# A change to a kernel

A Trainium2 kernel in raw Bass. Each change is traced through the code before it is run; then its result is given, and at the end why.

## The inputs

From the reference program:

~~~python
D_MODEL = 1024
BATCH = 1
SEQ = 1024
DEPTH = 2
DEC_BATCH = 8
DEC_SEQ = 1
PAST_LEN = 8192
PAGE_SIZE = 128
N_EVEN = (DEPTH + 1) // 2
N_ODD = DEPTH // 2
S5_WIDTH = D_MODEL // 2
S5_GROUP = 16
S5_GROUPS = S5_WIDTH // S5_GROUP
S5_STATE = 64
MLA_HEADS = 16
MLA_NOPE = 64
MLA_ROPE = 32
MLA_V = 64
MLA_Q_LORA = 384
MLA_KV_LORA = 256
MLA_THETA = 10000.0
MLA_SCALE = 1.0 / math.sqrt(MLA_NOPE + MLA_ROPE)
SWA_HEADS = 16
SWA_KV_HEADS = 4
SWA_HD = 64
SWA_GQ = SWA_HEADS // SWA_KV_HEADS
WINDOW = 128
ROT_DIM = SWA_HD // 4
ROPE_THETA = 500000.0
SWA_SCALE = 1.0 / math.sqrt(SWA_HD)
D_FF = 2816
CONV_W = 3
EPS = 1e-6
NEG = -1e30
Q_BLOCK = 128
EVEN_IN = S5_WIDTH + MLA_Q_LORA + MLA_KV_LORA + MLA_ROPE
EVEN_MIX = S5_WIDTH + MLA_HEADS * MLA_V
ODD_IN = (SWA_HEADS + 2 * SWA_KV_HEADS) * SWA_HD
ODD_MIX = SWA_HEADS * SWA_HD
kernel_name = 'hybrid_s5_mla_swa_convffn_step'
~~~

The reference program's inputs, by name, type and shape:

~~~text
x_prompt: float32 [1, 1024, 1024]
x_sample: float32 [8, 1, 1024]
page_table: int32 [8, 64]
state_s5_re: float32 [1, 8, 32, 64]
state_s5_im: float32 [1, 8, 32, 64]
cache_mla_ckv: float32 [1, 640, 128, 256]
cache_mla_krope: float32 [1, 640, 128, 32]
cache_swa_k: float32 [1, 8, 128, 4, 64]
cache_swa_v: float32 [1, 8, 128, 4, 64]
state_ffn_conv: float32 [2, 8, 2, 2816]
norm_mix: float32 [2, 1024]
norm_ffn: float32 [2, 1024]
final_norm: float32 [1024]
e_w_in: float32 [1, 1024, 1184]
e_s5_lam_re: float32 [1, 32, 64]
e_s5_lam_im: float32 [1, 32, 64]
e_s5_log_dt: float32 [1, 32]
e_s5_b_re: float32 [1, 32, 64, 16]
e_s5_b_im: float32 [1, 32, 64, 16]
e_s5_c_re: float32 [1, 32, 16, 64]
e_s5_c_im: float32 [1, 32, 16, 64]
e_s5_d: float32 [1, 512]
e_s5_w_glu: float32 [1, 512, 512]
e_s5_b_glu: float32 [1, 512]
e_q_norm: float32 [1, 384]
e_w_uq: float32 [1, 384, 16, 96]
e_kv_norm: float32 [1, 256]
e_w_uk: float32 [1, 256, 16, 64]
e_w_uv: float32 [1, 256, 16, 64]
e_w_out: float32 [1, 1536, 1024]
o_w_in: float32 [1, 1024, 1536]
o_sinks: float32 [1, 16]
o_w_out: float32 [1, 1024, 1024]
f_w_gate: float32 [2, 1024, 2816]
f_w_up: float32 [2, 1024, 2816]
f_conv_w: float32 [2, 3, 2816]
f_conv_b: float32 [2, 2816]
f_w_down: float32 [2, 2816, 1024]
~~~

## The kernel

This version passes the check below. Parts that the changes do not touch are left out, as marked.

~~~python
import math
from contextlib import ExitStack
import numpy as np
import concourse.bass as bass
from concourse import mybir
F32 = mybir.dt.float32
F32R = mybir.dt.float32r
I32 = mybir.dt.int32
ALU = mybir.AluOpType
ACT = mybir.ActivationFunctionType
AX = mybir.AxisListType.X
P = 128
D = 1024
KD = D // P
T = 1024
NS = 8
NT = T + NS
TT = NT // 3
QB = T // P
DFF = 2816
KF = DFF // P
# ... lines 22 to 41 left out
    def mark(self, ins):
        self.n = self.n + 1
        self.local += 1
        ins.then_inc(self.sem, 1)
    def settle(self):
        self.eng.wait_ge(self.sem, self.n)
    def link(self, ins):
        self.mark(ins)
        self.settle()
# ... lines 51 to 53 left out
    def leave(self, count, per):
        assert self.local == per, (self.local, per)
        self.n = self.base + count * per
class Slabs:
    def __init__(self, nc, sb, sem, ones):
        self.nc, self.ones = nc, ones
        self.raw = sb("slab_raw", [P, 2, KD, P])
        self.hi = nc.alloc_sbuf_tensor_at("sb_slab_hi", [P, 2, KD, P], F32R, offset=SLAB_AT)
        self.lo = nc.alloc_sbuf_tensor_at("sb_slab_lo", [P, 2, KD, P], F32R, offset=SLAB_AT + 2 * KD * P * 4)
        self.raw_in = [sem(f"slab_raw_in{s}") for s in range(2)]
        self.hi_done = [sem(f"slab_hi_done{s}") for s in range(2)]
        self.split_done = [sem(f"slab_split_done{s}") for s in range(2)]
        self.mm_done = [sem(f"slab_mm_done{s}") for s in range(2)]
        self.free = [sem(f"slab_tile_free{s}") for s in range(2)]
# ... lines 68 to 73 left out
    def load(self, sp, s, n, kc, src):
        sp.wait_ge(self.split_done[s], n + 1)
        sp.dma_start(self.raw[:, s, 0:kc, :], src).then_inc(self.raw_in[s], 16)
    def split(self, pool, s, n, kc):
        nc, raw = self.nc, self.raw[:, s, 0:kc, :]
        hi = self.hi[:, s, 0:kc, :]
        pool.wait_ge(self.raw_in[s], (n + self.rows) * 16 + 16)
        pool.wait_ge(self.mm_done[s], n + 1)
        one = self.ones[:, 0:1].unsqueeze(2).broadcast_to((P, kc, P))
# ... lines 83 to 86 left out
    def products(self, pe, s, n, kc, x_hi, x_lo, before=()):
        nc, out = self.nc, self.out[:, s]
        pe.wait_ge(self.split_done[s], n + 2)
        pe.wait_ge(self.free[s], n + 1)
        for k in range(kc):
            if k in before:
                before[k]()
            a, b = self.hi[:, s, k, :], self.lo[:, s, k, :]
            for t in range(3):
                cols = slice(t * TT, (t + 1) * TT)
                nc.tensor.matmul(out[:, t, 0:TT], a, x_hi(k)[:, cols], start=k == 0, stop=False)
                nc.tensor.matmul(out[:, t, 0:TT], b, x_hi(k)[:, cols], start=False, stop=False)
                last = nc.tensor.matmul(out[:, t, 0:TT], a, x_lo(k)[:, cols], start=False, stop=k == kc - 1)
        last.then_inc(self.mm_done[s], 1)
def build(nc, A, O):
    with ExitStack() as outer:
# ... lines 103 to 112 left out
        ones = osb("ones", [P, P])
        slabs = Slabs(nc, osb, sem, ones)
# ... lines 115 to 118 left out
        eps = osb("eps", [P, 1])
        rstd = osb("rstd", [P, NT])
# ... lines 121 to 128 left out
        V = nc.vector
# ... lines 130 to 150 left out
        hi, lo = lambda k: h_hi[:, k, :], lambda k: h_lo[:, k, :]
        norm_hi, norm_sq, norm_lo, norm_added, norm_sum, norm_root = (
            sem("norm_" + n) for n in ("hi_done", "sq_done", "lo_done", "added", "sum_done", "root_done"))
        chunk_in = [sem(f"chunk_in{k}") for k in range(KD)]
        def norm_act(act, i, m, x, gain, acc, sq):
            if gain is not None:
                nc.scalar.mul(hi(m), x, gain).then_inc(norm_hi, 1)
            if m >= 2:
                act.wait_ge(norm_added, 7 * i + m - 1)
            nc.scalar.activation(acc if m == 0 else sq, x, ACT.Square).then_inc(norm_sq, 1)
        def norm_dve(dve, i, m, x, gain, acc, sq):
            if gain is not None:
                dve.wait_ge(norm_hi, 8 * (i // 2) + m + 1)
                V.scalar_tensor_tensor(out=lo(m), in0=x, scalar=gain, in1=hi(m).bitcast(F32),
                                       op0=ALU.mult, op1=ALU.subtract).then_inc(norm_lo, 1)
            if m:
                dve.wait_ge(norm_sq, 8 * i + m + 1)
                if m >= 2:
                    dve.wait_ge(norm_added, 7 * i + m - 1)
                V.tensor_tensor(acc, acc, sq, ALU.add).then_inc(norm_added, 1)
# ... lines 171 to 175 left out
        def norm_roots(act, i, dst, width):
            for t in range(3):
                act.wait_ge(norm_sum, 3 * i + t + 1)
                nc.scalar.activation(rstd[:, t * TT:(t + 1) * TT], dst(t), ACT.Sqrt,
                                     scale=1.0 / width, bias=eps[:, 0:1]).then_inc(norm_root, 1)
# ... lines 181 to 210 left out
        with ExitStack() as ctx:
# ... lines 212 to 229 left out
            with nc.Block() as block:
# ... lines 231 to 274 left out
                def _(act):
# ... lines 276 to 300 left out
                    for i, (r, width) in enumerate(((q_r, QL), (kv_r, KVL))):
                        for t in range(3):
                            act.wait_ge(lat_sum, 3 * i + t + 1)
                            nc.scalar.activation(r[:, thirds[t]], tot(t), ACT.Sqrt, scale=1.0 / width,
                                                 bias=eps[:, 0:1]).then_inc(lat_root, 1)
                @block.vector
                def _(dve):
# ... lines 308 to 336 left out
                    def double(j, n0, n1):
# ... lines 338 to 340 left out
                        c0, s0 = tab[:, 0, :, n0:n1], tab[:, 1, :, n0:n1]
# ... lines 342 to 353 left out
                    def scale(i, r, c0, cols, g0):
# ... lines 355 to 443 left out
        with ExitStack() as ctx:
# ... lines 445 to 454 left out
            last, sp_out = few("s5_last", [P, 2, NTILE5]), few("s5_pout", [P, 2, NTILE5])
# ... lines 456 to 468 left out
            with nc.Block() as block:
# ... lines 470 to 595 left out
                def _(dve):
# ... lines 597 to 643 left out
                    c0, c1 = over(czw[:, 0], 4), over(czw[:, 1], 4)
# ... lines 645 to 661 left out
                    for q in range(4):
# ... lines 663 to 672 left out
                        first = ch.n
                        V.tensor_tensor(w[2], tc, si, ALU.mult)
                        ch.mark(V.tensor_tensor(w[3], tsn, sr, ALU.mult))
                        second = ch.n
# ... lines 677 to 723 left out
        with ExitStack() as ctx:
# ... lines 725 to 727 left out
            mm_done, gate_done = sem("glu_mm_done"), sem("glu_gate_done")
# ... lines 729 to 759 left out
        with ExitStack() as ctx:
# ... lines 761 to 791 left out
            with nc.Block() as block:
# ... lines 793 to 894 left out
                def _(act):
                    act.sem_inc(exp_done, 1)
                    act.sem_inc(t_ev, 1)
                    with act.Fori(0, 4) as gi:
# ... lines 899 to 911 left out
                        def exponential(u):
# ... lines 913 to 916 left out
                            nc.scalar.activation(prob[big][:, hh, 0:(qb + 1) * P], score(u), ACT.Exp, scale=MLA_SCALE,
                                                 bias=nmx[:, u % 4:u % 4 + 1],
# ... lines 919 to 1000 left out
        with ExitStack() as ctx:
# ... lines 1002 to 1008 left out
            flat = lambda c0, c1: z[:, c0:c1, :].rearrange("p a t -> p (a t)")
# ... lines 1010 to 1041 left out
            with nc.Block() as block:
# ... lines 1043 to 1151 left out
                def _(dve):
# ... lines 1153 to 1180 left out
                    def maximum(w):
                        n, k = w // NU, slice(w % 2, w % 2 + 1)
                        old = m_all[:, n:n + 1]
# ... lines 1184 to 1246 left out
        GROUPS = (4, 6, 6, 6)
        FIRST = [sum(GROUPS[:q]) for q in range(len(GROUPS))]
        FFN_PAIRS = 4 * len(GROUPS)
        HK, HT, QT = KD // 2, NT // 2, NT // 4
        ffn_small_in, ffn_conv, ffn_tapped, ffn_a, ffn_sum = (
            sem("ffn_" + n) for n in ("small_in", "conv_done", "tap_and_gelu", "a_done", "sum_done"))
        ffn_hi, ffn_lo, ffn_mm, ffn_copied, ffn_left, ffn_out = (
            sem("ffn_" + n) for n in ("w_hi", "w_lo", "product_done", "bank_copied", "bank_left", "a_out"))
        ffn_scaled, ffn_ahi, ffn_alo = sem("ffn_a_scaled"), sem("ffn_a_hi"), sem("ffn_a_lo")
        x_f32, x_hi_done, x_lo_done = sem("x_f32"), sem("x_hi_done"), sem("x_lo_done")
        a_dram = nc.dram_tensor("ffn_a_dram", (2, KF, P, NT), F32).ap()
        X1 = at("ffn_x1", 0, [P, HK, 2, 2, HT], F32R)
        X2 = at("ffn_x2", 8, [P, HK, 5, 2, HT], F32R)
        X1f, X2f = at("ffn_x1_f32", 0, [P, HK, 2, 2, HT]), at("ffn_x2_f32", 8, [P, HK, 5, 2, HT])
        T1f, T3f, T2f, T4f = (lambda k: X1f[:, k, 1, 1, :]), *((lambda k, q=q: X2f[:, k, q, 1, :]) for q in (2, 3, 4))
        B11, T1 = ((lambda k, r, q=q: X1[:, k, q, r, :]) for q in range(2))
        B21, B22, T3, T2, T4 = ((lambda k, r, q=q: X2[:, k, q, r, :]) for q in range(5))
# ... lines 1264 to 1270 stand in the diff
        g_parts = [[at(f"ffn_a{grp}_{r}", slot, [P, gs, NT], F32R) for r, slot in enumerate(G_AT[grp])]
                   for grp, gs in enumerate(GROUPS)]
        g_f32 = [at(f"ffn_a{grp}_f32", G_AT[grp][1], [P, gs, NT]) for grp, gs in enumerate(GROUPS)]
        a_hi, a_lo = g_parts[3]
        HALF = (slice(0, HT), slice(HT, NT))
        g_half = [g[:, 2 + HT * q:2 + HT * q + HT] for q in range(2)]
        u_half, r_half = [u[:, h] for h in HALF], [rstd[:, h] for h in HALF]
        w_gate, w_up = [slabs.raw[:, 0, HK * q:HK * q + HK, :] for q in range(2)], [slabs.raw[:, 1, HK * q:HK * q + HK, :] for q in range(2)]
        W_FROM = (w_gate[0], wt[:, :, :], w_gate[1], wt2[:, :, :], wt[:, :, :], w_up[0], w_up[1])
        W_SLOT = (1, 3, 2, 0, 1, 3, 2)
        w_slot = lambda t, q: t[:, W_SLOT[q] // 2, HK * (W_SLOT[q] % 2):HK * (W_SLOT[q] % 2) + HK, :]
# ... lines 1282 to 1288 stand in the diff
            def __init__(self, layer, f0, ci=0):
                self.layer, self.f0, self.j0, self.ci = layer, f0, layer * KF + f0, ci
            def f(self, d=0):
                return self.ci + (self.f0 + d)
            def n(self, per, more):
                return self.ci * per + (self.j0 * per + more)
        def x_lo_count(layer, q, k):
            if q < 2:
                n = 2 * k + q + 1
            elif q < 6:
                n = 8 + 4 * k + (0, 1, 2, 3)[q - 2] + 1
            else:
                n = 24 + k + 1
# ... lines 1302 to 1308 stand in the diff
                nc.scalar.mul(B11(m, 0), x[:, m, HALF[0]], g_m).then_inc(x_hi_done, 1)
                act.wait_ge(x_f32, XF * layer + m + 1)
# ... lines 1311 to 1318 stand in the diff
            nc.scalar.copy(T3(k, 0), T3f(k)).then_inc(x_hi_done, 1)
            act.wait_ge(x_f32, XF * layer + HK + 3 * k + 3)
            nc.scalar.copy(T4(k, 0), T4f(k)).then_inc(x_hi_done, 1)
        def x_dve(dve, layer, m, gain):
            n_h = XH * layer
            g_m = gain(m)
            f_at = lambda n: XF * layer + n
            def low(piece, k, src, n, scalar=None):
                dve.wait_ge(x_hi_done, n_h + n)
                hi_f = piece(k, 0).bitcast(F32)
                if scalar is None:
                    V.tensor_tensor(piece(k, 1), src, hi_f, ALU.subtract).then_inc(x_lo_done, 1)
                else:
                    V.scalar_tensor_tensor(out=piece(k, 1), in0=src, scalar=scalar, in1=hi_f, op0=ALU.mult,
                                           op1=ALU.subtract).then_inc(x_lo_done, 1)
            first, second = halves(m)
            if m < HK:
                V.tensor_tensor(T1f(m), first, second, ALU.subtract).then_inc(x_f32, 1)
# ... lines 1337 to 1342 left out
            dve.wait_ge(x_hi_done, n_h + h0)
            V.scalar_tensor_tensor(out=t3, in0=second, scalar=g_m, in1=t3, op0=ALU.mult, op1=ALU.subtract).then_inc(x_f32, 1)
            low(B21, k, first, h0 + 1, g_m)
            dve.wait_ge(x_f32, f_at(f0 + 1))
            V.scalar_tensor_tensor(out=t2, in0=x[:, k, HALF[0]], scalar=gain(k), in1=t3, op0=ALU.mult, op1=ALU.add).then_inc(x_f32, 1)
            dve.wait_ge(x_f32, f_at(f0 + 2))
            V.scalar_tensor_tensor(out=t4, in0=first, scalar=g_m, in1=t2, op0=ALU.mult, op1=ALU.subtract).then_inc(x_f32, 1)
# ... lines 1350 to 1352 left out
        def x_dve_last(dve, layer):
            for k in range(HK):
                t4 = T4f(k)
                dve.wait_ge(x_hi_done, XH * layer + 2 * HK + 6 * k + 6)
                V.tensor_tensor(T4(k, 1), t4, T4(k, 0).bitcast(F32), ALU.subtract).then_inc(x_lo_done, 1)
        def w_sum(dve, at_pair, q):
            n = at_pair.n
            if q == 0:
                dve.wait_ge(slabs.raw_in[1], n(16, 16 * W_BEFORE[at_pair.layer] + 16))
                V.tensor_tensor(wt[:, :, :], w_up[0], w_up[1], ALU.add).then_inc(ffn_sum, 1)
            elif q == 1:
                dve.wait_ge(slabs.raw_in[0], n(16, 16 * W_BEFORE[at_pair.layer] + 16))
                dve.wait_ge(ffn_sum, n(4, 1))
                V.tensor_tensor(wt2[:, :, :], wt[:, :, :], w_gate[0], ALU.subtract).then_inc(ffn_sum, 1)
            elif q == 2:
                dve.wait_ge(ffn_lo, n(7, 2))
                dve.wait_ge(ffn_sum, n(4, 2))
                V.tensor_tensor(wt[:, :, :], wt2[:, :, :], w_gate[1], ALU.subtract).then_inc(ffn_sum, 1)
            else:
                V.tensor_tensor(w_up[0], w_gate[0], w_up[0], ALU.subtract).then_inc(ffn_sum, 1)
        def w_high(act, at_pair, q):
            n = at_pair.n
            if q in (0, 2):
                act.wait_ge(slabs.raw_in[0], n(16, 16 * W_BEFORE[at_pair.layer] + 16))
            elif q == 6:
                act.wait_ge(slabs.raw_in[1], n(16, 16 * W_BEFORE[at_pair.layer] + 16))
            else:
                act.wait_ge(ffn_sum, n(4, {1: 1, 3: 2, 4: 3, 5: 4}[q]))
            if q >= 4:
                act.wait_ge(ffn_mm, n(7, q - 3))
            elif not (isinstance(at_pair.ci, int) and at_pair.f0 == 0):
                act.wait_ge(ffn_mm, n(7, (-2, -1, 0, -3)[q]))
            nc.scalar.copy(w_slot(slabs.hi, q), W_FROM[q]).then_inc(ffn_hi, 1)
        def ffn_sp(sp, layer, n):
# ... lines 1387 to 1390 left out
            def keep(p):
                sp.wait_ge(ffn_a, p.n(1, 1))
                sp.dma_start(a_dram[layer, one(p.f())].rearrange("a p t -> p (a t)"), c[:, :]).then_inc(ffn_out, 16)
            for s in range(2):
                sp.wait_ge(slabs.split_done[s], n + 1)
                sp.dma_start(slabs.raw[:, s, :, :], rows(0, s)).then_inc(slabs.raw_in[s], 16)
            with sp.Fori(0, KF - 1) as ci:
                p = Pair(layer, 0, ci)
                for s in range(2):
                    sp.wait_ge(ffn_lo, p.n(7, 6 + s))
                    sp.dma_start(slabs.raw[:, s, :, :], rows(ci + 1, s)).then_inc(slabs.raw_in[s], 16)
                keep(p)
# ... lines 1403 to 1411 stand in the diff
                                   A["f_w_down"][layer, bass.ds(mi * 2 + (s + 2 * skip), 1), :, FIRST[grp]:FIRST[grp] + gs, :]
                                   .rearrange("a p k m -> p (a k) m"))
                n += KD // 2
        def ffn_store(sp, layer):
            sp.wait_ge(ffn_a, KF * (layer + 1))
            store(sp, O["p_conv"][layer], tail[:, :, :])
            store(sp, O["s_conv"][layer], new[:, :, :, :])
        def ffn_pool(pool, layer, n):
            slabs.rows += KF
            with pool.Fori(0, KF) as ci:
                p = Pair(layer, 0, ci)
                for q in range(7):
                    pool.wait_ge(ffn_hi, p.n(7, q + 1))
                    nc.gpsimd.tensor_tensor(w_slot(slabs.lo, q), W_FROM[q], w_slot(slabs.hi, q).bitcast(F32),
                                            ALU.subtract).then_inc(ffn_lo, 1)
            end = Pair(layer, KF - 1)
            pool.wait_ge(ffn_mm, end.n(7, 5))
            slabs.split(pool, 0, n, GROUPS[0])
            pool.wait_ge(ffn_mm, end.n(7, 7))
            slabs.split(pool, 1, n, GROUPS[0])
            for grp, gs in enumerate(GROUPS):
                skip = grp == 0
                with pool.Fori(0, KD // 2 - skip) as mi:
                    for s in range(2):
                        slabs.split(pool, s, mi + (n + skip), gs)
                n += KD // 2
# ... lines 1438 to 1459 stand in the diff
            def product(p, q, paced=False):
                pe.wait_ge(ffn_lo, p.n(7, q + 1))
                whi, wlo = w_slot(slabs.hi, q), w_slot(slabs.lo, q)
                for k in range(HK):
                    if paced:
                        pe.wait_ge(x_lo_done, x_lo_count(layer, q, k))
                    for h in range(2):
                        cols = slice(h * QT, (h + 1) * QT)
                        out, xh, xl = bank_of[q][:, h], X_OF[q](k, 0)[:, cols], X_OF[q](k, 1)[:, cols]
                        nc.tensor.matmul(out, whi[:, k, :], xh, start=k == 0, stop=False)
# ... lines 1470 to 1496 stand in the diff
            for grp, gs in enumerate(GROUPS):
                g_hi, g_lo = g_parts[grp]
                mul_hi, mul_lo = lambda k: g_hi[:, k, :], lambda k: g_lo[:, k, :]
                by_thirds = last_pair is not None and grp + 1 == len(GROUPS)
                slabs.products(pe, 0, n, gs, mul_hi, mul_lo,
                               {k: (lambda k=k: pe.wait_ge(ffn_alo, k0 + FIRST[grp] + k + 1)) for k in range(gs)})
                slabs.products(pe, 1, n, gs, mul_hi, mul_lo)
                with pe.Fori(0, KD // 2 - 1 - by_thirds) as mi:
                    for s in range(2):
                        slabs.products(pe, s, mi + (n + 1), gs, mul_hi, mul_lo)
# ... lines 1507 to 1512 stand in the diff
        def a_high(act, layer, grp, ks):
            for k in ks:
                act.wait_ge(ffn_scaled, layer * KF + FIRST[grp] + k + 1)
                nc.scalar.copy(g_parts[grp][0][:, k, :], g_f32[grp][:, k, :]).then_inc(ffn_ahi, 1)
        def a_scale(dve, layer, grp, k):
            uses = (4, 4, 4, 4, 3, 3)[k]
            dve.wait_ge(chunk_in[k], 32 + 16 * (layer * uses + grp + (1 if k < 4 else 0)))
            part = g_f32[grp][:, k, :]
            V.tensor_tensor(part, part, rstd[:, :], ALU.mult).then_inc(ffn_scaled, 1)
        def a_low(dve, layer, grp, k):
            dve.wait_ge(ffn_ahi, layer * KF + FIRST[grp] + k + 1)
            a_h, a_l = (t[:, k, :] for t in g_parts[grp])
# ... lines 1525 to 1563 stand in the diff
            for grp in (2, 3):
                for s in range(2):
                    act.wait_ge(slabs.mm_done[s], n + 4 * (grp - 1) + 1)
                if grp == 3:
                    act.wait_ge(ffn_out, end.n(16, 16))
                a_load(act, layer, grp, range(GROUPS[grp]))
                a_high(act, layer, grp, range(GROUPS[grp]))
# ... lines 1571 to 1643 stand in the diff
                for m in range(count if final else KD):
                    dve.wait_ge(slabs.mm_done[m % 2], n + m // 2 + 2)
                    V.tensor_tensor(v3(x[:, m, :]), v3(x[:, m, :]), slabs.out[:, m % 2, :, 0:TT],
                                    ALU.add).then_inc(slabs.free[m % 2], 1)
                    if final:
                        last(m)
                    else:
                        if m < GROUPS[grp + 1]:
# ... lines 1652 to 1656 left out
        acc, sq = z[:, 8, :], z[:, 9, :]
# ... lines 1658 to 1684 left out
        def out_parts(act, src, p, passes, n):
            if p >= 2:
                for s in range(2):
                    act.wait_ge(slabs.mm_done[s], n + 4 * (p - 1) + 1)
            for k in range(4):
                nc.scalar.copy(m_parts(p, passes)[0][:, k, :], src(k)).then_inc(part_hi, 1)
        def out_rests(dve, src, p, passes, p0):
            for k in range(4):
                dve.wait_ge(part_hi, p0 + 4 * p + k + 1)
                m_hi, m_lo = m_parts(p, passes)
                V.tensor_tensor(m_lo[:, k, :], src(k), m_hi[:, k, :].bitcast(F32),
                                ALU.subtract).then_inc(part_lo, 1)
        def out_norm_act(act, i, n, gain, count=KD):
            for m in range(count):
                act.wait_ge(slabs.free[m % 2], n + m // 2 + 2)
                norm_act(act, i, m, x[:, m, :], gain(m) if gain else None, acc, sq)
        def ffn_enter_act(act, layer, i, n, n_ffn, gain):
            p = Pair(layer, 0)
# ... lines 1703 to 1728 stand in the diff
            V.tensor_tensor(v3(x[:, m, :]), v3(x[:, m, :]), slabs.out[:, m % 2, :, 0:TT],
                            ALU.add).then_inc(slabs.free[m % 2], 1)
        def norm_after(dve, i, gain):
            def after(m):
                if m:
                    norm_dve(dve, i, m - 1, x[:, m - 1, :], gain(m - 1) if gain else None, acc, sq)
                if m == KD - 1:
# ... lines 1736 to 1739 left out
        with ExitStack() as ctx:
# ... lines 1741 to 1744 left out
            n_out, n_ffn, n_in = slabs.take(12), slabs.take(FFN_PAIRS), slabs.take(6)
            rots_in, vt_done, vt_ev = sem("rots_in"), sem("swa_vt_done"), sem("swa_vt_ev")
            swap8 = [q ^ 8 for q in range(32)]
            with nc.Block() as block:
                @block.sync
                def _(sp):
# ... lines 1751 to 1755 left out
                    sp.wait_ge(slabs.free[0], n_in - 2)
# ... lines 1757 to 1769 left out
                def _(pe):
                    out_pe(pe, 3, n_out, 0)
                    sums = lambda i, *t: lambda: [norm_sums(pe, i, acc, tot, q) for q in t]
                    pair = lambda i: ({**paced(pe, i), 6: lambda: (pe.wait_ge(norm_lo, 8 * (i // 2) + 7), sums(i, 0, 1)())}, {2: sums(i, 2)})
# ... lines 1774 to 1835 left out
        with ExitStack() as ctx:
# ... lines 1837 to 1867 left out
            with nc.Block() as block:
# ... lines 1869 to 1890 left out
                def _(pe):
# ... lines 1892 to 1929 left out
                    def pair(i, before, after):
                        for j in range(UN):
                            if ahead(i, j, after):
                                scores(*ahead(i, j, after))
                            if back(i, j, before, 1):
                                turn(*back(i, j, before, 1))
                            if back(i, j, before, 2):
                                values(*back(i, j, before, 2))
# ... lines 1938 to 1946 left out
                def _(act):
# ... lines 1948 to 1962 left out
                    def outputs(i, j):
                        s, p, half = units[j]
                        c0 = 4 * p + 2 * half
# ... lines 1966 to 1968 left out
                    def pair(i, before):
                        for j in range(UN):
                            exponential(i, j)
                            if back(i, j, before, 1):
                                turned(*back(i, j, before, 1))
                            if back(i, j, before, 3):
                                outputs(*back(i, j, before, 3))
# ... lines 1976 to 1983 left out
                def _(dve):
# ... lines 1985 to 2017 left out
                    def pair(i, before, after):
                        for j in range(UN):
                            if back(i, j, before, 1):
                                normalise(*back(i, j, before, 1))
                            if ahead(i, j, after):
                                maximum(*ahead(i, j, after))
                            if back(i, j, before, 1):
                                turned(*back(i, j, before, 1))
# ... lines 2026 to 2047 left out
            with nc.Block() as block:
# ... lines 2049 to 2052 left out
                def _(pe):
                    MM = nc.tensor.matmul
                    pe.wait_ge(in1, 16)
                    for n in range(NS):
                        for p in range(2):
                            for par in range(2):
                                c0 = (n * 2 + p) * 4
# ... lines 2060 to 2075 left out
                    for n in range(NS):
                        for p in range(2):
                            for par in range(2):
                                c0 = ((n * 2 + p) * 2 + par) * 4
# ... lines 2080 to 2090 left out
                def _(dve):
# ... lines 2092 to 2118 left out
                    V.tensor_tensor(nh(es1[:, :]), sink, nh(m_all[:, :]), ALU.subtract).then_inc(dv1, 1)
# ... lines 2120 to 2137 left out
        with ExitStack() as ctx:
# ... lines 2139 to 2141 left out
            n_out, n_ffn = slabs.take(8), slabs.take(FFN_PAIRS)
            n_end = slabs.used
            y_done = sem("y_done")
            end_mm, end_x, end_sq, end_acc, end_sum, end_root, end_dg, end_spread = (
                sem("end_" + q) for q in ("mm", "x", "sq", "acc", "sum", "root", "dg", "spread"))
            thirds = [slice(t * TT, (t + 1) * TT) for t in range(3)]
            TQ = TT // 4
            end_pair = z[:, 9, 0:2 * TT].rearrange("p (a t) -> p a t", a=2)
            end_r = z[0:TQ, 9, 2 * TT:2 * TT + 12]
# ... lines 2151 to 2171 stand in the diff
            def token_sums(pe, t):
                pe.wait_ge(end_acc, t + 1)
                for b in range(4):
                    c0 = t * TT + b * TQ
                    m = nc.tensor.matmul(slabs.out[0:TQ, 0, t, TT + b:TT + b + 1], acc[:, c0:c0 + TQ], ones[:, 0:1],
                                         start=True, stop=True)
                m.then_inc(end_sum, 1)
            def spread(pe, t):
                pe.wait_ge(end_dg, t + 1)
                nc.tensor.matmul(end_scale(t), ones[0:TQ, :], rstd[0:TQ, thirds[t]], start=True, stop=True).then_inc(end_spread, 1)
            with nc.Block() as block:
# ... lines 2183 to 2201 left out
                def _(act):
# ... lines 2203 to 2208 left out
                    for t in range(3):
# ... lines 2210 to 2214 left out
                        nc.scalar.activation(end_r[:, 4 * t:4 * t + 4], end_tot(t), ACT.Sqrt,
                                             scale=1.0 / D, bias=eps[0:TQ, 0:1]).then_inc(end_root, 1)
                @block.vector
                def _(dve):
# ... lines 2219 to 2234 left out
                    def pair_squares(t):
                        dve.wait_ge(end_sq, t + 1)
                        dve.wait_ge(norm_added, 7 * 4 + KD - 3)
                        part = acc[:, thirds[t]]
# ... lines 2239 to 2287 left out
    A = {"x": x.reshape(KD, P, NT)}
# ... lines 2289 to 2353 left out
    A = {k: nc.dram_tensor(k, v.shape, _mybir.dt.from_np(v.dtype), kind="ExternalInput").ap() for k, v in arrays.items()}
# ... lines 2355 to 2373 left out
~~~

## The check

Each version is built for the chip and then run in the instruction-level simulator with its race detector on. The run must end, and the outputs must be finite and agree with the reference within bounds. A version can fail by a data race, a semaphore race, a deadlock, NaN or inf, wrong values, a read of memory that it has not written, or a refusal by the build. The simulator fills memory that was never written with NaN and refuses most reads of bytes that still belong to an earlier tile.

## Change 1, to the kernel above

~~~diff
--- before.py
+++ after.py
@@ -1264,7 +1264,7 @@
         tail_place = placer(28)
         g, c, u = tail_place("ffn_g", [P, NT + 2]), tail_place("ffn_c", [P, NT]), tail_place("ffn_u", [P, NT])
         wt, wt2 = tail_place("ffn_wt", [P, HK, P]), tail_place("ffn_wt2", [P, HK, P])
-        s1 = tail_place("ffn_s1", [P, HT])
+        s1, vb = tail_place("ffn_s1", [P, HT]), tail_place("ffn_v", [P, HT])
         taps, past = tail_place("ffn_taps", [P, KF, 4]), tail_place("ffn_past", [P, KF, 2, NS])
         new, tail = tail_place("ffn_new", [P, KF, 2, NS]), tail_place("ffn_tail", [P, KF, 2])
         G_AT = ((0, 4), (16, 22), (0, 6), (16, 22))
@@ -1282,7 +1282,7 @@
         X_OF = (B11, T1, B21, T2, B22, T3, T4)
         two = lambda ap: ap.rearrange("p (a b) -> p a b", a=2)
         W_BEFORE = {}
-        XF, XH, XL = 16, 32, 28
+        XF, XH, XL = 17, 32, 28
         def one(f):
             return slice(f, f + 1) if isinstance(f, int) else bass.ds(f, 1)
         class Pair:
@@ -1302,7 +1302,10 @@
             return XL * layer + n
         def halves(m):
             return x[:, m, HALF[0]], x[:, m, HALF[1]]
-        def x_act(act, layer, m, gain):
+        def x_temp(act, m, gain):
+            k = m - HK
+            nc.scalar.mul(T3f(k), x[:, k, HALF[1]], gain(k)).then_inc(x_hi_done, 1)
+        def x_act(act, layer, m, gain, n_ffn, highs=()):
             n = XH * layer
             g_m = gain(m)
             if m < HK:
@@ -1311,8 +1314,11 @@
                 nc.scalar.mul(T1(m, 0), T1f(m), g_m).then_inc(x_hi_done, 1)
                 return
             k = m - HK
-            nc.scalar.mul(T3f(k), x[:, k, HALF[1]], gain(k)).then_inc(x_hi_done, 1)
             nc.scalar.mul(B21(k, 0), x[:, m, HALF[0]], g_m).then_inc(x_hi_done, 1)
+            for q in highs:
+                if q == 2:
+                    act.wait_ge(slabs.mm_done[1], n_ffn + 1)
+                w_high(act, Pair(layer, 0), q)
             act.wait_ge(x_f32, XF * layer + HK + 3 * k + 2)
             nc.scalar.copy(T2(k, 0), T2f(k)).then_inc(x_hi_done, 1)
             nc.scalar.mul(B22(k, 0), x[:, m, HALF[1]], g_m).then_inc(x_hi_done, 1)
@@ -1403,9 +1409,11 @@
             for s in range(2):
                 sp.wait_ge(ffn_lo, Pair(layer, KF - 1).n(7, 6 + s))
                 slabs.load(sp, s, n, GROUPS[0], A["f_w_down"][layer, s, :, 0:GROUPS[0], :])
+            for s in range(2):
+                slabs.load(sp, s, n + 1, GROUPS[0], A["f_w_down"][layer, 2 + s, :, 0:GROUPS[0], :])
             keep(Pair(layer, KF - 1))
             for grp, gs in enumerate(GROUPS):
-                skip = grp == 0
+                skip = 2 if grp == 0 else 0
                 with sp.Fori(0, KD // 2 - skip) as mi:
                     for s in range(2):
                         slabs.load(sp, s, mi + (n + skip), gs,
@@ -1438,22 +1446,14 @@
         def ffn_banks():
             flat = slabs.out.rearrange("p a b c -> p (a b) c")
             return flat[:, 0:2, 0:QT], flat[:, 4:6, 0:QT], extra[:, 0:2, 0:QT], flat[:, 2:4, 0:QT]
-        ST = TT // 2
         def ffn_sum_at(t):
-            flat = slabs.out.rearrange("p a b c -> p (a b) c")
-            return (flat[:, 0:2], extra, flat[:, 4:6])[t][:, :, QT:QT + ST]
+            return slabs.out.rearrange("p a b c -> p (a b) c")[:, (4, 5, 2)[t], 0:TT]
         def ffn_sums(pe, i):
             pe.wait_ge(norm_added, 7 * i + 7)
             for t in range(3):
-                for h in range(2):
-                    c0 = t * TT + h * ST
-                    m = nc.tensor.matmul(ffn_sum_at(t)[:, h], ones[:, :], acc[:, c0:c0 + ST], start=True, stop=True)
-                m.then_inc(norm_sum, 1)
+                nc.tensor.matmul(ffn_sum_at(t), ones[:, :], acc[:, t * TT:(t + 1) * TT], start=True, stop=True).then_inc(norm_sum, 1)
         def ffn_roots(act, i):
-            for t in range(3):
-                act.wait_ge(norm_sum, 3 * i + t + 1)
-                nc.scalar.activation(rstd[:, t * TT:(t + 1) * TT].rearrange("p (a b) -> p a b", a=2), ffn_sum_at(t), ACT.Sqrt,
-                                     scale=1.0 / D, bias=eps[:, 0:1]).then_inc(norm_root, 1)
+            norm_roots(act, i, ffn_sum_at, D)
         def ffn_pe(pe, layer, n, i, last_pair=None):
             bA, bB, bC, bD = ffn_banks()
             bank_of = (bA, bC, bB, bA, bD, bA, bC)
@@ -1470,27 +1470,25 @@
                         nc.tensor.matmul(out, wlo[:, k, :], xh, start=False, stop=False)
                         m = nc.tensor.matmul(out, whi[:, k, :], xl, start=False, stop=k == HK - 1)
                 m.then_inc(ffn_mm, 1)
-            def products(p, first=False):
+            def products(p, first=False, second=False):
                 for q in range(7):
                     if first and q in (0, 2):
                         pe.wait_ge(slabs.free[q // 2], n + 1)
-                    if q == 0 and not first:
-                        pe.wait_ge(ffn_left, p.n(7, -1))
-                    if q == 1 and not first:
-                        pe.wait_ge(ffn_left, p.n(7, 0))
+                    if not first and q < 2:
+                        pe.wait_ge(ffn_left, p.n(7, q - 1))
+                    if second and q == 2:
+                        pe.wait_ge(norm_root, 3 * i + 3)
                     if q == 3:
                         pe.wait_ge(ffn_copied, p.n(1, 1))
                     if q in (5, 6):
                         pe.wait_ge(ffn_left, p.n(7, q - 4))
-                        if first:
-                            pe.wait_ge(norm_root, 3 * i + q - 4)
                     product(p, q, first)
-                    if first and q == 4:
-                        pe.wait_ge(ffn_left, p.n(7, 2))
+                    if second and q == 0:
                         ffn_sums(pe, i)
             products(Pair(layer, 0), True)
-            with pe.Fori(0, KF - 1) as ci:
-                products(Pair(layer, 1, ci))
+            products(Pair(layer, 1), second=True)
+            with pe.Fori(0, KF - 2) as ci:
+                products(Pair(layer, 2, ci))
             end = Pair(layer, KF - 1)
             pe.wait_ge(ffn_left, end.n(7, 6))
             k0 = layer * KF
@@ -1507,6 +1505,17 @@
                 n += KD // 2
                 if by_thirds:
                     last_pair(pe, n - 1, gs)
+        LATE = {5: c, 6: u}
+        def early_squares(act, i):
+            for m in (5, 6):
+                nc.scalar.activation(LATE[m][:, 0:NT], x[:, m, :], ACT.Square).then_inc(norm_sq, 1)
+        def late_squares(act, i):
+            act.wait_ge(norm_added, 7 * i + 4)
+            nc.scalar.activation(sq, x[:, 7, :], ACT.Square).then_inc(norm_sq, 1)
+        def add_square(dve, i, m):
+            dve.wait_ge(norm_sq, 8 * i + m + 1)
+            dve.wait_ge(norm_added, 7 * i + m - 1)
+            V.tensor_tensor(acc, acc, sq if m in (4, 7) else LATE[m][:, 0:NT], ALU.add).then_inc(norm_added, 1)
         def a_load(act, layer, grp, ks):
             for k in ks:
                 act.dma_start(g_f32[grp][:, k, :], a_dram[layer, FIRST[grp] + k]).then_inc(chunk_in[k], 16)
@@ -1525,39 +1534,54 @@
             V.tensor_tensor(a_l, g_f32[grp][:, k, :], a_h.bitcast(F32), ALU.subtract).then_inc(ffn_alo, 1)
         def ffn_act(act, layer, n, i):
             bA, bB, bC, bD = ffn_banks()
-            def pair(p, kind):
+            def pair(p, kind, held=()):
                 nxt = Pair(layer, p.f0 + 1, p.ci)
                 last = kind == "last"
                 tap = lambda q: taps[:, one(p.f()), q:q + 1].rearrange("p a b -> p (a b)")
                 act.wait_ge(ffn_mm, p.n(7, 1))
                 nc.scalar.copy(two(s1), bA).then_inc(ffn_copied, 1)
                 w_high(act, p, 4)
+                if kind == "first":
+                    early_squares(act, i)
                 w_high(act, p, 5)
                 if last:
                     a_load(act, layer, 0, range(GROUPS[0]))
                 w_high(act, p, 6)
-                if kind == "first":
-                    ffn_roots(act, i)
+                for part in held:
+                    part()
                 if not last:
                     w_high(act, nxt, 0)
-                act.wait_ge(ffn_left, p.n(7, 4))
-                if kind != "first" or layer:
-                    act.wait_ge(ffn_out, p.n(16, 0))
-                nc.scalar.activation(c[:, :], g[:, 2:], ACT.Identity, scale=tap(2), bias=tap(3)).then_inc(ffn_tapped, 1)
-                if last:
-                    a_high(act, layer, 0, (0, 1))
-                else:
+                def tapped():
+                    if kind == "first":
+                        act.wait_ge(x_f32, XF * layer + XF)
+                    else:
+                        act.wait_ge(ffn_left, p.n(7, 4))
+                    if kind != "first" or layer:
+                        act.wait_ge(ffn_out, p.n(16, 0))
+                    nc.scalar.activation(c[:, :], g[:, 2:], ACT.Identity, scale=tap(2), bias=tap(3)).then_inc(ffn_tapped, 1)
+                def gelu():
+                    act.wait_ge(ffn_conv, p.n(1, 1))
+                    nc.scalar.activation(c[:, :], c[:, :], ACT.Gelu_apprx_tanh).then_inc(ffn_tapped, 1)
+                if kind == "first":
+                    late_squares(act, i)
                     for q in (1, 2, 3):
                         w_high(act, nxt, q)
-                act.wait_ge(ffn_conv, p.n(1, 1))
-                nc.scalar.activation(c[:, :], c[:, :], ACT.Gelu_apprx_tanh).then_inc(ffn_tapped, 1)
+                    ffn_roots(act, i)
+                    return tapped, gelu
+                if last:
+                    a_high(act, layer, 0, range(GROUPS[0]))
+                tapped()
+                if not last:
+                    for q in (1, 2, 3):
+                        w_high(act, nxt, q)
+                gelu()
             act.wait_ge(ffn_small_in, 32 * layer + 32)
-            pair(Pair(layer, 0), "first")
-            with act.Fori(0, KF - 2) as ci:
-                pair(Pair(layer, 1, ci), "")
+            held = pair(Pair(layer, 0), "first")
+            pair(Pair(layer, 1), "second", held)
+            with act.Fori(0, KF - 3) as ci:
+                pair(Pair(layer, 2, ci), "")
             end = Pair(layer, KF - 1)
             pair(end, "last")
-            a_high(act, layer, 0, (2, 3))
             act.wait_ge(ffn_mm, end.n(7, 7))
             a_load(act, layer, 1, range(GROUPS[1]))
             a_high(act, layer, 1, range(GROUPS[1]))
@@ -1571,73 +1595,112 @@
         def ffn_dve(dve, ch, layer, n, i, x, last, count=KD):
             bA, bB, bC, bD = ffn_banks()
             CH = 5
-            def pair(p, kind):
+            def pair(p, kind, held=()):
                 nxt = Pair(layer, p.f0 + 1, p.ci)
                 end = kind == "last"
                 f = p.f()
                 tap = lambda q: taps[:, one(f), q:q + 1].rearrange("p a b -> p (a b)")
                 old = lambda q: past[:, one(f), q, :].rearrange("p a b -> p (a b)")
+                def up_sums():
+                    dve.wait_ge(ffn_mm, p.n(7, 4))
+                    ch.settle()
+                    V.tensor_tensor(two(s1), bA, two(s1), ALU.add).then_inc(ffn_left, 1)
+                    dve.wait_ge(ffn_left, p.n(7, 1))
+                    V.tensor_tensor(two(vb), two(s1), bC, ALU.subtract).then_inc(ffn_left, 1)
+                def ups():
+                    dve.wait_ge(ffn_mm, p.n(7, 6))
+                    V.tensor_tensor(two(u_half[1]), bA, two(vb), ALU.add).then_inc(ffn_left, 1)
+                    V.tensor_tensor(two(u_half[0]), bA, two(s1), ALU.add).then_inc(ffn_left, 1)
+                def first_up():
+                    dve.wait_ge(ffn_mm, p.n(7, 7))
+                    dve.wait_ge(ffn_left, p.n(7, 6))
+                    V.tensor_tensor(two(u_half[0]), bC, two(u_half[0]), ALU.add).then_inc(ffn_left, 1)
+                def conv(between=()):
+                    V.tensor_copy(tail[:, one(f), :], g[:, T:T + 2])
+                    V.tensor_copy(new[:, one(f), 1, :], g[:, 2 + T:2 + NT])
+                    dve.wait_ge(ffn_tapped, p.n(2, 1))
+                    ch.mark(V.scalar_tensor_tensor(out=c[:, T:NT], in0=old(1), scalar=tap(1), in1=c[:, T:NT],
+                                                   op0=ALU.mult, op1=ALU.add))
+                    ch.mark(V.scalar_tensor_tensor(out=c[:, 0:T], in0=g[:, 1:1 + T], scalar=tap(1), in1=c[:, 0:T],
+                                                   op0=ALU.mult, op1=ALU.add))
+                    for b in between:
+                        b()
+                    ch.settle()
+                    ch.mark(V.scalar_tensor_tensor(out=c[:, T:NT], in0=old(0), scalar=tap(0), in1=c[:, T:NT],
+                                                   op0=ALU.mult, op1=ALU.add))
+                    V.scalar_tensor_tensor(out=c[:, 0:T], in0=g[:, 0:T], scalar=tap(0), in1=c[:, 0:T],
+                                           op0=ALU.mult, op1=ALU.add).then_inc(ffn_conv, 1)
+                def row():
+                    dve.wait_ge(ffn_tapped, p.n(2, 2))
+                    dve.wait_ge(ffn_left, p.n(7, 7))
+                    V.tensor_tensor(c[:, :], c[:, :], u[:, :], ALU.mult).then_inc(ffn_a, 1)
+                def late_row():
+                    dve.wait_ge(ffn_left, p.n(7, 4))
+                    V.tensor_tensor(g[:, 2:], g[:, 2:], rstd[:, :], ALU.mult).then_inc(x_f32, 1)
                 dve.wait_ge(ffn_mm, p.n(7, 3))
                 dve.wait_ge(ffn_copied, p.n(1, 1))
                 ch.mark(V.tensor_tensor(bB, bB, two(s1), ALU.add))
-                dve.wait_ge(ffn_mm, p.n(7, 4))
-                ch.settle()
-                V.tensor_tensor(two(s1), bA, two(s1), ALU.add).then_inc(ffn_left, 1)
-                dve.wait_ge(ffn_left, p.n(7, 1))
-                V.tensor_tensor(two(u_half[1]), two(s1), bC, ALU.subtract).then_inc(ffn_left, 1)
                 if kind == "first":
+                    up_sums()
+                    x_dve_last(dve, layer)
+                    for m in (4, 5, 6):
+                        add_square(dve, i, m)
+                    V.tensor_copy(two(g_half[0]), bB).then_inc(ffn_left, 1)
+                    dve.wait_ge(ffn_mm, p.n(7, 5))
+                    dve.wait_ge(ffn_left, p.n(7, 2))
+                    V.tensor_tensor(two(g_half[1]), two(vb), bD, ALU.subtract).then_inc(ffn_left, 1)
+                    dve.wait_ge(norm_added, 7 * i + 6)
+                    ups()
+                    add_square(dve, i, 7)
+                    w_sum(dve, nxt, 0)
+                    w_sum(dve, nxt, 1)
+                    first_up()
+                    w_sum(dve, nxt, 2)
+                    w_sum(dve, nxt, 3)
                     norm_inverse(dve, ch, i)
+                    return late_row, conv, row
+                if kind == "second":
+                    held[0]()
+                if end:
+                    a_scale(dve, layer, 0, 0)
+                up_sums()
+                if kind == "second":
+                    dve.wait_ge(x_f32, XF * layer + XF)
+                    for part in held[1:]:
+                        part()
                 V.tensor_tensor(two(g_half[0]), bB, two(r_half[0]), ALU.mult).then_inc(ffn_left, 1)
                 if end:
-                    a_scale(dve, layer, 0, 0)
                     a_scale(dve, layer, 0, 1)
+                    a_scale(dve, layer, 0, 2)
                 dve.wait_ge(ffn_mm, p.n(7, 5))
                 dve.wait_ge(ffn_left, p.n(7, 2))
-                ch.link(V.tensor_tensor(bD, two(u_half[1]), bD, ALU.subtract))
+                ch.link(V.tensor_tensor(bD, two(vb), bD, ALU.subtract))
                 V.tensor_tensor(two(g_half[1]), bD, two(r_half[1]), ALU.mult).then_inc(ffn_left, 1)
                 if not end:
                     w_sum(dve, nxt, 0)
                     w_sum(dve, nxt, 1)
-                dve.wait_ge(ffn_mm, p.n(7, 6))
-                V.tensor_tensor(two(u_half[1]), bA, two(u_half[1]), ALU.add).then_inc(ffn_left, 1)
-                V.tensor_tensor(two(u_half[0]), bA, two(s1), ALU.add).then_inc(ffn_left, 1)
+                ups()
                 if end:
                     a_low(dve, layer, 0, 0)
                     a_low(dve, layer, 0, 1)
+                    a_scale(dve, layer, 0, 3)
+                    a_low(dve, layer, 0, 2)
+                    a_low(dve, layer, 0, 3)
                 dve.wait_ge(ffn_left, p.n(7, 4))
-                V.tensor_copy(tail[:, one(f), :], g[:, T:T + 2])
-                V.tensor_copy(new[:, one(f), 1, :], g[:, 2 + T:2 + NT])
-                dve.wait_ge(ffn_tapped, p.n(2, 1))
-                ch.mark(V.scalar_tensor_tensor(out=c[:, T:NT], in0=old(1), scalar=tap(1), in1=c[:, T:NT],
-                                               op0=ALU.mult, op1=ALU.add))
-                ch.link(V.scalar_tensor_tensor(out=c[:, 0:T], in0=g[:, 1:1 + T], scalar=tap(1), in1=c[:, 0:T],
-                                               op0=ALU.mult, op1=ALU.add))
-                ch.mark(V.scalar_tensor_tensor(out=c[:, T:NT], in0=old(0), scalar=tap(0), in1=c[:, T:NT],
-                                               op0=ALU.mult, op1=ALU.add))
-                V.scalar_tensor_tensor(out=c[:, 0:T], in0=g[:, 0:T], scalar=tap(0), in1=c[:, 0:T],
-                                       op0=ALU.mult, op1=ALU.add).then_inc(ffn_conv, 1)
-                dve.wait_ge(ffn_mm, p.n(7, 7))
-                dve.wait_ge(ffn_left, p.n(7, 6))
-                V.tensor_tensor(two(u_half[0]), bC, two(u_half[0]), ALU.add).then_inc(ffn_left, 1)
-                if end:
-                    for k in (2, 3):
-                        a_scale(dve, layer, 0, k)
-                    for k in (2, 3):
-                        a_low(dve, layer, 0, k)
-                else:
+                conv((first_up,))
+                if not end:
                     w_sum(dve, nxt, 2)
                     w_sum(dve, nxt, 3)
-                dve.wait_ge(ffn_tapped, p.n(2, 2))
-                dve.wait_ge(ffn_left, p.n(7, 7))
-                V.tensor_tensor(c[:, :], c[:, :], u[:, :], ALU.mult).then_inc(ffn_a, 1)
+                row()
             dve.wait_ge(ffn_small_in, 32 * layer + 32)
             ch.link(V.memset(g[:, 0:2], 0.0))
             V.tensor_copy(new[:, :, 0, :], past[:, :, 1, :])
-            pair(Pair(layer, 0), "first")
-            with dve.Fori(0, KF - 2) as ci:
+            held = pair(Pair(layer, 0), "first")
+            pair(Pair(layer, 1), "second", held)
+            with dve.Fori(0, KF - 3) as ci:
                 ch.enter(ci, CH)
-                pair(Pair(layer, 1, ci), "")
-            ch.leave(KF - 2, CH)
+                pair(Pair(layer, 2, ci), "")
+            ch.leave(KF - 3, CH)
             pair(Pair(layer, KF - 1), "last")
             for grp, gs in enumerate(GROUPS):
                 final = grp + 1 == len(GROUPS)
@@ -1703,26 +1766,28 @@
             for m in range(KD):
                 act.wait_ge(slabs.free[m % 2], n + m // 2 + 2)
                 if m == KD - 1:
-                    w_high(act, p, 2)
-                    w_high(act, p, 3)
-                x_act(act, layer, m, gain)
-                norm_act(act, i, m, x[:, m, :], None, acc, sq)
-                if m == KD - 2:
-                    w_high(act, p, 0)
-                    w_high(act, p, 1)
+                    x_temp(act, m, gain)
+                if m < HK:
+                    x_act(act, layer, m, gain, n_ffn)
+                else:
+                    x_act(act, layer, m, gain, n_ffn, {KD - 3: (0,), KD - 2: (1, 2), KD - 1: (3,)}.get(m, ()))
+                if HK - 1 <= m < KD - 2:
+                    x_temp(act, m + 1, gain)
+                if m <= HK:
+                    norm_act(act, i, m, x[:, m, :], None, acc, sq)
         def ffn_enter_dve(dve, layer, i, m, n, gain):
             p = Pair(layer, 0)
             dve.wait_ge(slabs.free[m % 2], n + m // 2 + 2)
-            x_dve(dve, layer, m, gain)
-            if m:
-                norm_dve(dve, i, m - 1, x[:, m - 1, :], None, acc, sq)
             if m == KD - 2:
                 w_sum(dve, p, 0)
+            if m == KD - 1:
+                w_sum(dve, p, 2)
+            x_dve(dve, layer, m, gain)
+            if m == KD - 2:
                 w_sum(dve, p, 1)
+            if 0 < m <= HK:
+                norm_dve(dve, i, m - 1, x[:, m - 1, :], None, acc, sq)
             if m == KD - 1:
-                x_dve_last(dve, layer)
-                norm_dve(dve, i, m, x[:, m, :], None, acc, sq)
-                w_sum(dve, p, 2)
                 w_sum(dve, p, 3)
         def out_add(dve, n, m):
             dve.wait_ge(slabs.mm_done[m % 2], n + m // 2 + 2)
@@ -2151,21 +2216,23 @@
             end_tot = lambda t: slabs.out[0:TQ, 0, t, TT:TT + 4]
             end_scale = lambda t: slabs.out[:, 0, t, 0:TT]
             def last_pair(pe, n, gs):
-                for s in range(2):
-                    pe.wait_ge(slabs.split_done[s], n + 2)
-                    pe.wait_ge(slabs.free[s], n + 1)
-                between = {(1, 1, 2): lambda: token_sums(pe, 0), (2, 0, 3): lambda: spread(pe, 0), (2, 1, 2): lambda: token_sums(pe, 1)}
-                for t in range(3):
-                    for s in range(2):
-                        out = slabs.out[:, s, t, 0:TT]
-                        for k in range(gs):
-                            if (t, s, k) in between:
-                                between[t, s, k]()
-                            whi, wlo = slabs.hi[:, s, k, :], slabs.lo[:, s, k, :]
-                            nc.tensor.matmul(out, whi, a_hi[:, k, thirds[t]], start=k == 0, stop=False)
-                            nc.tensor.matmul(out, wlo, a_hi[:, k, thirds[t]], start=False, stop=False)
-                            m = nc.tensor.matmul(out, whi, a_lo[:, k, thirds[t]], start=False, stop=k == gs - 1)
-                    m.then_inc(end_mm, 1)
+                pe.wait_ge(slabs.split_done[0], n + 2)
+                pe.wait_ge(slabs.free[0], n + 1)
+                between = {(2, 0, 1): lambda: token_sums(pe, 0), (2, 1, 2): lambda: spread(pe, 0), (2, 1, 4): lambda: token_sums(pe, 1)}
+                for s, t in ((0, 0), (0, 1), (1, 0), (1, 1), (0, 2), (1, 2)):
+                    if (s, t) == (1, 0):
+                        pe.wait_ge(slabs.split_done[1], n + 2)
+                        pe.wait_ge(slabs.free[1], n + 1)
+                    out = slabs.out[:, s, t, 0:TT]
+                    for k in range(gs):
+                        if (t, s, k) in between:
+                            between[t, s, k]()
+                        whi, wlo = slabs.hi[:, s, k, :], slabs.lo[:, s, k, :]
+                        nc.tensor.matmul(out, whi, a_hi[:, k, thirds[t]], start=k == 0, stop=False)
+                        nc.tensor.matmul(out, wlo, a_hi[:, k, thirds[t]], start=False, stop=False)
+                        m = nc.tensor.matmul(out, whi, a_lo[:, k, thirds[t]], start=False, stop=k == gs - 1)
+                    if s:
+                        m.then_inc(end_mm, 1)
                 spread(pe, 1)
                 token_sums(pe, 2)
                 spread(pe, 2)
~~~

### Trace

1. The diff, in order.
   - Tail: adds `vb` [P, HT]. `XF` goes from 16 to 17.
   - `x_temp` is split out of `x_act`, and `x_act` takes `highs` with a `mm_done[1]` wait.
   - `ffn_sp` prefetches slabs n+1 before the last `keep`; `skip` becomes 2.
   - `ffn_sum_at` moves to flat banks 4, 5, 2. Sums and roots move to the second pair.
   - Squares 5 and 6 go to `c` and `u`; square 7 is late.
   - `ffn_act` and `ffn_dve` defer the first pair's tap, conv, gelu and row.
   - The enter functions are reordered, and `last_pair` takes a new (s, t) order.

2. `vb` adds 516*4 = 2064 bytes. The printed tail tiles total 21896 bytes and become 23960. The placer's limit is left out, so no refusal follows. `vb` is first written by `V.tensor_tensor(two(vb), two(s1), bC, ALU.subtract)`, before either reader.

3. Does moving `x_temp` break the `x_hi_done` order? ACT issues x_temp(4), (5), (6) at the ends of m = 3, 4, 5, and x_temp(7) at the start of m = 7. Each follows the previous chunk's high parts and precedes its own B21, so the order per k is still temp, B21, T2, B22, T3, T4, giving 8+24 = 32. It reads x[:, k] with k ≤ 3, already final. T3f(2) is now written with products 6 and 7 possibly open. Previously B21 of that same k region was written with product 7 open, and products 6 and 7 share their moving parts. The count and the region hold.

4. Early weights. q0 and q1 use slots 1 and 3, the upper halves `HK:2*HK` of each slab; the out products use four chunks, the lower halves. q2 goes to slab 1's lower half, behind `act.wait_ge(slabs.mm_done[1], n_ffn + 1)`, which is product 7 of the out phase. q3 goes to slab 0's lower half later on the same queue; PE matmuls complete in order, so product 6 is done. High order is 0 | 1, 2 | 3, matching `ffn_hi`. At m = 6 DVE issues w_sum 0 before x_dve, so q1 gets `ffn_sum` 1. At m = 7 w_sum 2 waits `ffn_lo` 2, which needs q1 only. There is no cycle.

5. Square counts. Enter gives squares 0..4 (`norm_sq` 5) and additions 1..3 (`norm_added` 3). `add_square` 4, 5, 6 wait for 3, 4, 5 and reach 6. `late_squares` waits 7i+4, so `sq` has been read. `add_square` 7 waits 6 and reaches 7. Totals are 8 and 7, as the bases require.

6. Are `c` and `u` free for squares? ACT writes them after `ffn_mm` 1, so PE has finished the out products. In layer 1, ACT already passed `ffn_out` end.n(16,16) of layer 0, which follows the last row's read of `u` and store of `c`. `ups` overwrites `u` after `dve.wait_ge(norm_added, 7 * i + 6)`, so square 6 has been read. The tap overwrites `c` after `x_f32` reaches XF*layer+17, behind the norm chain. Closed.

7. `ffn_left` in the first pair: s1 1, vb 2, g copy 3, g_half[1] 4, u halves 5 and 6, first_up 7. The other pairs give the same. PE q5 waits 1, q6 waits 2, the next q0 waits 6 and the next q1 waits 7. `x_dve_last` now runs after `ffn_mm` 4; PE needs those low parts only at q6 (x_lo 25..28), so PE reaches q3 without them.

8. Do the sums land on live banks? Banks 4 and 5 are bB, and bank 2 belongs to bD. In pair 1 the sums follow q0, which waited `ffn_left` 6, past both reads (3 and 4). They wait `norm_added` 7, which needs late square 7, and that needs only `norm_added` 4. Product q2 into bB waits `norm_root` 3i+3, and q4 into bD comes later. ACT reads each of banks 4, 5, 2 after its own sum, while PE may write only the later sums' banks and extra (q1). Each sum is 344 fp32 columns, inside one 512-column bank as the Trainium skill's PSUM page requires.

9. Can the deferred row deadlock? ACT in pair 1 copies s1, issues highs 4, 5, 6, then waits `x_f32` 17. DVE does `late_row` after `ffn_mm` 10 (7+3) and needs nothing from that tap. DVE then does up_sums (`ffn_mm` 11) and conv, waiting `ffn_tapped` 1; ACT's gelu waits `ffn_conv` 1; the row gives `ffn_a` 1. SP sits in keep(0) meanwhile, but both rows(1) loads are already issued, and pair 2's weights are asked for only after the row. `late_row` waits `ffn_left` 4 before reading g; DVE's next writes to g follow conv, which waited for the tap. Values: the copied g times rstd equals the old product form.

10. DVE chain counts in a middle pair: bB mark, bD link, two conv marks, one mark after `settle`: 5 = CH. The ACT and DVE loops run 19 trips from pair 2 to pair 20, and pair 21 is last; `leave(KF - 3, CH)` agrees. In layer 1, `x_f32` starts from 17 because 4+12+1 were issued.

11. Last pair. `a_load` of group 0 targets slots 0..8, X1, after high 5 waited `ffn_mm` 2 of that pair, so B11 and T1 are finished. Rows 0..3 were stored, since ACT passed `ffn_out` of earlier pairs. ACT's four highs wait scaled 1..4. DVE scales 0, then 1 and 2, lows 0 and 1, scales 3, lows 2 and 3. Low 0 needs high 0 only, and scale 3 precedes low 3. No cycle.

12. SP prefetch. The n+1 loads wait `split_done` n+2, meaning split n, which needs `ffn_mm` 7 of pair 21. Nothing there needs keep(21); only group 3's load waits for that store. The loop then covers mi = 0, 1 at n+2 and n+3, indices 2*mi+s+4 = 4..7. Slabs 0..7 are each loaded once.

13. `last_pair`. `end_mm` rises at (1,0), (1,1), (1,2), when both slabs' thirds are complete. Slab 1's waits precede its first use. token_sums(0), spread(0), token_sums(1) keep their order, all before `end_mm` 3. They write banks (0,0) and (0,1) while (0,2) or (1,2) is open, so the `start=True` clear, which the Trainium skill's PSUM page limits to bank and written quadrants, spares open groups. DVE's end code is partly left out; its relative order of demands is preserved.

14. The riskiest access is the second pair's sums in bB and bD, closed by `pe.wait_ge(ffn_left, p.n(7, q - 1))` and `pe.wait_ge(norm_root, 3 * i + 3)`. No printed line produces a fault. The remaining doubt is the unseen placement around `vb`. The forecast is a pass.

Verdict before the run: it passes the check (chance of passing: 83 in 100).

### Result

The version passed the check. It also gave the right result on a Trainium2 chip.

## Why change 1 passed

A near version deadlocked:

~~~text
DeadlockException: Deadlock detected!
simulate(): machine quiescent with 45 timeline(s) still parked — deadlock:
  core 0 I-12896: parked on SemWait { wait: SyncWait { sync_type: semaphore, id: 212, ant_name: Some("ffn_w_hi"), wait_mode: sem_ge_reg, wait_value: None, wait_reg: Some("Pool_tmp_12893") }, receive_overhead_ns: 35 }
  core 0 I-13864: parked on SemWait { wait: SyncWait { sync_type: semaphore, id: 213, ant_name: Some("ffn_w_lo"), wait_mode: sem_ge_imm, wait_value: Some(12), wait_reg: None }, receive_overhead_ns: 29 }
~~~

From that version to this one:

~~~diff
--- before.py
+++ after.py
@@ -1656,6 +1656,8 @@
                     w_sum(dve, nxt, 1)
                     first_up()
+                    w_sum(dve, nxt, 2)
+                    w_sum(dve, nxt, 3)
                     norm_inverse(dve, ch, i)
-                    return late_row, conv, lambda: (w_sum(dve, nxt, 2), w_sum(dve, nxt, 3)), row
+                    return late_row, conv, row
                 if kind == "second":
                     held[0]()
~~~

The change moves the first pair's tap, gelu, conv and row into the second pair. The danger is a cycle between ACT and DVE. In pair 1, ACT issues `w_high(act, p, 4)` before `for part in held:`, and that copy waits for `ffn_sum` 4 + 3 = 7. On DVE, conv waits for `ffn_tapped` 1, which the held tap raises.

The passing version issues `w_sum(dve, nxt, 2)` and `w_sum(dve, nxt, 3)` in the first pair, before `norm_inverse(dve, ch, i)`. These raise `ffn_sum` to 7 and 8, so highs 4 and 5 can run. `w_sum` 2 waits for `ffn_lo` 9; ACT's high 1 feeds it before its roots, so this adds no cycle.

The near version put the two sums in a lambda after conv. ACT then waits for sum 7, while DVE waits in conv for the tap behind it. The message fits: `ffn_w_lo` with wait value 12 is 7 + 5, pair 1's product 4 in layer 0. The Pool wait on `ffn_w_hi` is likely for high 12; its value sits in a register. The two printed lines name neither ACT nor DVE, so that pair comes from the code. The rule also comes from the code: a producer must not stand behind a wait that its consumer's queue satisfies later.

This version also gave the right result on the chip; the near version on a chip is not run.

The trace in hindsight. Step 9 asked the right question but left out the deciding wait: highs 4 and 5 need `ffn_sum` 7 and 8, so the pass was only partly explained.

Step 1, "Sums and roots move to the second pair": only PE's sums do. On ACT, `ffn_roots(act, i)` is still issued in the first pair, after the next pair's highs 1 to 3.

Step 8, "that needs only `norm_added` 4": ACT's highs 4 to 6 and the next pair's high 0 also stand ahead of it.

Step 11, "targets slots 0..8": `g_f32[0]` starts at slot 4, so four rows load slots 4 to 7; the highs write 0 to 3.

Step 12, "needs `ffn_mm` 7 of pair 21": slab 0's split needs only 5.

Steps 2, 3, 4 and 13 rested partly on left-out placement, out-phase or end code. The result settles the doubt around `vb` and the end order for this version.

To carry over. When work is deferred into a later iteration, list every wait standing before it on each queue, including those inside helpers such as `w_high`, and check that each producer is issued before the other queue waits for the deferred work.
